# A change to a kernel

A Trainium2 kernel in Tile for eight cores. Each change is traced through the code before it is run; then its result is given, and at the end why.

## The inputs

From the reference program:

~~~python
D_MODEL = 1024
BATCH = 1
SEQ = 512
DEPTH = 1
HEAD_DIM = 64
MIX_WIDTH = D_MODEL
FOX_WIDTH = MIX_WIDTH // 2
SB_WIDTH = MIX_WIDTH - FOX_WIDTH
N_FOX_HEADS = FOX_WIDTH // HEAD_DIM
N_SB_HEADS = SB_WIDTH // HEAD_DIM
IN_PROJ_WIDTH = 3 * FOX_WIDTH + 3 * SB_WIDTH + N_FOX_HEADS
Q_BLOCK = 128
N_MEM = 256
N_XATTN_HEADS = 4
XATTN_HEAD_DIM = D_MODEL // N_XATTN_HEADS
N_GROUPS = 4
EXPERTS_PER_GROUP = 4
N_EXPERTS = N_GROUPS * EXPERTS_PER_GROUP
TOP_K_IN_GROUP = 2
D_FF_EXPERT = D_MODEL // 4
EPS = 1e-6
kernel_name = "hymba_fox_stickbreak_hmoe_layer"
_drawn_inputs = setup_float32
def setup_float32(seed: int = 0) -> dict:
    key = jax.random.key(0)
    ks = jax.random.split(key, 24)
    f32 = jnp.float32
    nrm = lambda k, shape, scale: jax.random.normal(k, shape, f32) * scale
    gain = lambda k, shape: 1.0 + 0.02 * jax.random.normal(k, shape, f32)
    L = DEPTH
    return {
        "x": jax.random.normal(ks[0], (BATCH, SEQ, D_MODEL), f32),
        "mem": jax.random.normal(ks[1], (BATCH, N_MEM, D_MODEL), f32),
        "norm_mix": gain(ks[2], (L, D_MODEL)),
        "w_in": nrm(ks[3], (L, D_MODEL, IN_PROJ_WIDTH), D_MODEL ** -0.5),
        "b_forget": 3.0 + 0.5 * jax.random.normal(ks[4], (L, N_FOX_HEADS), f32),
        "norm_fox_out": gain(ks[5], (L, FOX_WIDTH)),
        "norm_sb_out": gain(ks[6], (L, SB_WIDTH)),
        "w_out": nrm(ks[7], (L, MIX_WIDTH, D_MODEL), MIX_WIDTH ** -0.5),
        "norm_xattn": gain(ks[8], (L, D_MODEL)),
        "norm_mem": gain(ks[9], (L, D_MODEL)),
        "w_xq": nrm(ks[10], (L, D_MODEL, D_MODEL), D_MODEL ** -0.5),
        "w_xkv": nrm(ks[11], (L, D_MODEL, 2 * D_MODEL), D_MODEL ** -0.5),
        "w_xo": nrm(ks[12], (L, D_MODEL, D_MODEL), D_MODEL ** -0.5),
        "norm_ffn": gain(ks[13], (L, D_MODEL)),
        "w_router_group": nrm(ks[14], (L, D_MODEL, N_GROUPS), D_MODEL ** -0.5),
        "b_router_group": nrm(ks[15], (L, N_GROUPS), 0.01),
        "w_router_expert": nrm(ks[16], (L, D_MODEL, N_EXPERTS), D_MODEL ** -0.5),
        "b_router_expert": nrm(ks[17], (L, N_EXPERTS), 0.01),
        "w_exp_gate": nrm(ks[18], (L, N_EXPERTS, D_MODEL, D_FF_EXPERT), D_MODEL ** -0.5),
        "w_exp_up": nrm(ks[19], (L, N_EXPERTS, D_MODEL, D_FF_EXPERT), D_MODEL ** -0.5),
        "w_exp_down": nrm(ks[20], (L, N_EXPERTS, D_FF_EXPERT, D_MODEL), D_FF_EXPERT ** -0.5),
        "norm_final": gain(ks[21], (D_MODEL,)),
    }
def setup_float32(seed=0):
    import zlib
    import numpy as np
    out = dict(_drawn_inputs(seed))
    spreads = {}
    factors = {'norm_fox_out': 3.122,
     'norm_sb_out': 3.081,
     'norm_xattn': 8.0,
     'norm_mem': 8.0,
     'norm_ffn': 2.87,
     'b_router_group': 64.0,
     'b_router_expert': 6.866,
     'norm_final': 7.56}
    for name, (base, spread) in spreads.items():
        noise = np.random.default_rng([zlib.crc32(name.encode()), seed]).standard_normal(out[name].shape)
        drawn = base * np.exp(spread * noise) if base else spread * noise
        out[name] = __import__('jax').numpy.asarray(drawn.astype(out[name].dtype))
    for name, factor in factors.items():
        out[name] = (out[name] * factor).astype(out[name].dtype)
    return out
def setup_inputs():
    return {k: jnp.asarray(v).astype(jnp.bfloat16) for k, v in setup_float32(0).items()}
~~~

## The kernel

This version passes the check below. Parts that the changes do not touch are left out, as marked.

~~~python
import contextlib
import numpy as np
import ml_dtypes
import concourse.bass as bass
import concourse.tile as tile
from concourse import mybir
BF = mybir.dt.bfloat16
H16 = mybir.dt.float16
F32 = mybir.dt.float32
FR = mybir.dt.float32r
ACT = mybir.ActivationFunctionType
ALU = mybir.AluOpType
AX = mybir.AxisListType
GROUPS = [list(range(8))]
ALL8 = ("core_a", "core_b", "hbm")
PAIRS = ("core_b", "hbm", "core_a")
EPS = 1e-6
NEG = -1e30
def input_shard_spec():
    return {
        "mem": (None, ALL8, None),
        "b_forget": (None, ALL8),
        "w_xo": (None, ("core_a", "core_b"), None),
        "w_exp_gate": (None, PAIRS, None, None),
        "w_exp_up": (None, PAIRS, None, None),
        "w_exp_down": (None, PAIRS, None, None),
    }
def _tables():
    i = np.arange(128)
    r, c = i[:, None], i[None, :]
    ident = (r == c).astype(np.float32)
    mask_qk = np.where(c > r, NEG, 0.0)
    mask_kq = np.where(r > c, NEG, 0.0)
    mask_sb = np.where(r >= c, NEG, 0.0)
    ones = np.ones((128, 128))
    blk = (r // 64 == c // 64).astype(np.float32)
    tb = np.concatenate([mask_qk, mask_kq, mask_sb, ones, blk], axis=1)
    triu = np.where(r <= c, 1.0, 0.0)
    ntri = np.where(r >= c, -1.0, 0.0)
    shift = np.where(c == r + 64, 1.0, 0.0)
    tf = np.concatenate([triu, ntri, -ones, ones, shift], axis=1)
    bf = ml_dtypes.bfloat16
    upto = (r <= c)[:64, :64].astype(np.float32)
    slot = np.ones((64, 1)) * (1 + np.arange(64))[None, :]
    ts = np.concatenate([upto, slot], axis=1)
    fold = (r // 2 == c // 2).astype(np.float32)
    return ident.astype(bf), ident.astype(np.float32), tb.astype(bf), tf.astype(np.float32), ts.astype(bf), fold
def kernel(tc, ins, outs):
    nc = tc.nc
    out = outs[0]
    V, S, T, P, Y = nc.vector, nc.scalar, nc.tensor, nc.gpsimd, nc.sync
    idb_d, idf_d, tb_d, tf_d, ts_d, fold_d = (nc.inline_tensor(a, name=n) for a, n in zip(
        _tables(), ("idb_const", "idf_const", "tb_const", "tf_const", "ts_const", "fold_const")))
    ET = mybir.EngineType
    es = contextlib.ExitStack()
    with es:
        cp_ = es.enter_context(tc.sbuf_pool(name="const", bufs=1))
        wp = es.enter_context(tc.sbuf_pool(name="work", bufs=1))
        ps = es.enter_context(tc.psum_pool(name="ps", bufs=8))
        def sb(shape, dt, name, tag=None):
            return wp.tile(shape, dt, name=name, tag=tag or name)
        def cb_(shape, dt, name):
            return cp_.tile(shape, dt, name=name)
        def bank(name, shape=None, dt=F32):
            return ps.tile(shape or [128, 512], dt, name=name, tag="bank")
        @contextlib.contextmanager
        def collective(shared_outs, sems):
            with tc.collective(replica_groups=GROUPS, shared_outs=shared_outs, sems=sems) as cc:
                def send(dst, src, sem, repeat=None, rearrange=None):
                    if repeat:
                        inc = cc.remote_dma_broadcast_einops(dst, src, remote_sem=cc.sems[sem], repeat=repeat)
                    else:
                        inc = cc.remote_dma_broadcast_einops(dst, src, remote_sem=cc.sems[sem], rearrange=rearrange)
                    return lambda: cc.wait_inc(cc.sems[sem], inc, acquire=[dst])
                yield cc, send
        def mm(o, l, r, start, stop=True):
            T.matmul(o, lhsT=l, rhs=r, start=start, stop=stop, skip_group_check=True)
        epst = cb_([128, 1], F32, "epst")
        V.memset(epst[:], EPS)
        def rstd(dst, src, n, name):
            t = sb(list(dst.shape), F32, f"rstd_{name}")
            S.activation(t[:], src, ACT.Ln, scale=1.0 / n, bias=epst[0:dst.shape[0], :])
            S.activation(dst, t[:], ACT.Exp, scale=-0.5)
        LNEXP = "natural_log_exp_and_others"
# ... lines 85 to 91 left out
        S.dma_start(out=idb[:], in_=idb_d[:, :])
        ident = idb[:]
        gst0 = cb_([16, 128], BF, "gst0")
        for i, n in enumerate(["norm_mix", "norm_mem"]):
            S.dma_start(out=gst0[i * 8:(i + 1) * 8, :], in_=ins[n][0].rearrange("(k p) -> k p", p=128))
        idf = cb_([128, 128], F32, "idf")
        P.dma_start(out=idf[:], in_=idf_d[:, :])
        identF = idf[:]
        identR = idf[:].bitcast(FR)
        S.preload_act_table_set(LNEXP)
# ... lines 102 to 106 left out
        for j, base in enumerate((512, 2048, 0, 1536)):
            Y.dma_start(out=wraw[:, :, j * 64:(j + 1) * 64], in_=w_in[:, :, bass.ds(pid * 64 + base, 64)])
        Y.dma_start(out=wfr[:], in_=w_in[:, :, 3072:3080], allow_slow_non_contiguous=True)
        tb = cb_([128, 640], BF, "tb")
        Y.dma_start(out=tb[:], in_=tb_d[:, :])
        mask_qk, mask_kq, mask_sb, ones, blk = (tb[:, i * 128:(i + 1) * 128] for i in range(5))
        for j, base in enumerate((1024, 2560)):
            Y.dma_start(out=wraw[:, :, 256 + j * 64:320 + j * 64], in_=w_in[:, :, bass.ds(pid * 64 + base, 64)])
# ... lines 115 to 123 left out
        def load_late():
            Y.dma_start(out=xown[:], in_=ins["x"][0, bass.ds(pid * 64, 64), :])
            Y.dma_start(out=wkv[:, :, 128:384], in_=w_xkv[:, :, bass.ds((pid // 2) * 256 + 1024, 256)])
            Y.dma_start(out=wxo[:], in_=ins["w_xo"][0].rearrange("(k p) n -> p k n", p=128))
        wout = cb_([128, 8, 1024], BF, "wout")
        def load_wout():
            for h in range(2):
                Y.dma_start(out=wout[h * 64:h * 64 + 64, :, :], in_=ins["w_out"][0, h * 512:h * 512 + 512, :].rearrange("(k p) n -> p k n", p=64))
# ... lines 132 to 147 left out
        ms = sb([32, 1024], F32, "ms")
        qxz = sb([128, 8, 128], H16, "qxz")
        wz = cb_([128, 512], BF, "wz")
        V.memset(wz[:], 0.0)
        kk32 = sb([128, 512], F32, "kk")
        kb32 = sb([128, 512], F32, "kb")
        V.memset(kk32[64:128, :], 0.0)
        V.memset(kb32[0:64, :], 0.0)
        kk, kb_ = kk32[:].bitcast(FR), kb32[:].bitcast(FR)
        V.tensor_tensor_reduce(msq[:], mraw[:], mraw[:], 1.0, 0.0, ALU.mult, ALU.add, ssm[:])
        def keep_warm(n):
            warm = bank("warm")
            for _ in range(n):
                mm(warm[:], wz[:, 0:128], wz[:], True)
        keep_warm(9)
        g0p = bank("g0p", [128, 16], BF)
        T.transpose(g0p[:], gst0[:], ident[0:16, 0:16])
        g_mm = cb_([128, 16], F32, "g_mm")
        V.memset(va[:], 1.0)
        V.memset(vb[:], 0.0)
        V.tensor_copy(g_mm[:], g0p[:])
        g_mix, g_mem = g_mm[:, 0:8], g_mm[:, 8:16]
        S.activation(junk[:], xraw[:, 0, :], ACT.Square, accum_out=ssx[:, 0:1])
        S.activation(junk[:], xraw[:, 1, :], ACT.Square, accum_out=ssx[:, 1:2])
        rstd(rsm[:], ssm[:], 1024, "m")
        S.activation(junk[:], xraw[:, 3, :], ACT.Square, accum_out=ssx[:, 3:4])
        uT = sb([128, 8, 512], FR, "uT", "big16")
        tps = [bank(f"tp{b}", [128, 2, 512], BF) for b in range(4)]
        def x_transposes(i):
            for k in range(8):
                T.transpose(tps[k // 2][:, k % 2, i * 128:(i + 1) * 128], xraw[:, i, k * 128:(k + 1) * 128], ident)
        x_transposes(0)
        x_transposes(1)
        x_transposes(2)
        x_transposes(3)
        keep_warm(3)
        V.tensor_tensor_reduce(junk2[:], xraw[:, 2, :], xraw[:, 2, :], 1.0, 0.0, ALU.mult, ALU.add, ssx[:, 2:3])
        V.tensor_scalar(ms[:], mraw[:], rsm[:], None, op0=ALU.mult)
        mtp = bank("mtp", [128, 8, 32])
        for k in range(8):
            T.transpose(mtp[:, k, :], ms[:, k * 128:(k + 1) * 128], identF[0:32, 0:32])
        rsx = sb([128, 4], F32, "rsx")
        rsxh = sb([128, 2, 4], BF, "rsxh")
        def evict(k):
            S.activation(uT[:, k, :], tps[k // 2][:, k % 2, :], ACT.Copy, scale=g_mix[:, k:k + 1])
            V.tensor_scalar(uT[:, 4 + k, :], tps[2 + k // 2][:, k % 2, :], g_mix[:, 4 + k:5 + k], None, op0=ALU.mult)
        evict(0)
        rstd(rsx[:], ssx[:], 1024, "x")
        evict(1)
        V.tensor_copy(rsxh[:, 0], rsx[:])
# ... lines 198 to 213 left out
        KO = (0, 4, 1, 5, 2, 6, 3, 7)
        def proj(p, c0, c1, n0=0, n1=8):
            for n_ in range(n0, n1):
                k = KO[n_]
                mm(p, wf[:, k, c0:c1], uT[:, k, :], n_ == 0, n_ == 7)
        qq = sb([128, 512], FR, "qq")
        vT = sb([128, 512], FR, "vT")
# ... lines 221 to 226 left out
        for t in range(2):
            for i in range(4):
                mm(rsp[:, i * 128:(i + 1) * 128], rsxh[:, t, i:i + 1].to_broadcast([128, 128]), ident, t == 0 and i == 0)
        proj(pk[:], 0, 128, 4, 8)
        pfo = bank("pfo", [64, 8])
# ... lines 232 to 242 left out
        P.tensor_copy(wf[:, :, 256:384], wraw[:, :, 256:384])
        P.memset(qxz[:], 0.0)
        half = P.partition_id() % 2
        mnh = sb([128, 8, 128], H16, "mnh")
# ... lines 247 to 254 left out
        bneg = sb([128, 1], F32, "bneg")
        V.tensor_scalar(bneg[:], bfr[:], -1.0, None, op0=ALU.mult)
        V.tensor_copy(xown[0:1, 0:1], kk[0:1, 0:1].bitcast(F32))
        load_late()
        fps = bank("fps", [128, 4])
        mm(fps[:], identF[0:64, :], frecv[:, 0:8:2], True)
        mm(fps[:], tf[0:64, 512:640], frecv[:, 1:8:2], False)
        V.tensor_tensor(qq[:], pq[:], rsb[:], op=ALU.mult)
        V.tensor_copy(wout[0:1, 0, 0:1], qq[0:1, 0:1])
# ... lines 264 to 267 left out
        for i in (2, 3):
            V.tensor_tensor(fzx[:, i:i + 1], fzx[:, i - 1:i], fz[:, i - 1:i], op=ALU.add)
        pv = bank("pv")
        proj(pv[:], 256, 384, 0, 4)
# ... lines 272 to 275 left out
        spv = [spz[:, off[i]:off[i] + 512 - 128 * i] for i in range(4)]
        def z_mm(kb):
            mm(zt[kb], kb_[:, kb * 128:(kb + 1) * 128], qq[:, kb * 128:512], kb != 3)
            mm(zt[kb][:, 0:128], ident, mask_sb, False)
        for kb in (0, 1, 3):
            z_mm(kb)
        pc = bank("pc", [128, 4])
        mm(pc[:], triu, fz[:], True)
        mm(pc[:], onesR, fzx[:], False)
        z_mm(2)
        S.activation(spv[0], zt[0], ACT.Softplus)
        for kb in (3, 1, 2):
            S.activation(spv[kb], zt[kb], ACT.Softplus)
        S.preload_act_table_set(LNEXP)
        s1a, s1b, s1c = bank("s1a"), bank("s1b"), bank("s1c")
        s1 = [s1b[:, 384:512], s1c[:, 0:256], s1b[:, 0:384], s1a[:, 0:512]]
        SO = (3, 1, 2, 0)
# ... lines 293 to 295 left out
        for i in SO:
            mm(s1[i][:, i * 128:(i + 1) * 128], ident, mask_qk, False)
        Kf = sb([128, 8, 2, 256], H16, "Kf", "xraw")
        og = sb([128, 8, 64], F32, "og")
        VWf = sb([128, 8, 2, 512], H16, "VWf", "big16")
        Kfv = Kf[:].rearrange("p r h f -> p r (h f)")
        VWfv = VWf[:].rearrange("p r h f -> p r (h f)")
        col_b = collective([Kfv, og[:], VWfv], 3)
        cc, send = col_b.__enter__()
        mx = sb([128, 4], F32, "mx")
        nm = sb([128, 4], BF, "nm")
        cc_ = sb([128, 4], F32, "cc_")
        V.tensor_copy(cc_[:], pc[:])
        ccd = sb([128, 4, 128], FR, "ccd")
        for j in range(4):
            V.tensor_scalar(ccd[:, j], identF, cc_[:, j:j + 1], None, op0=ALU.mult)
        for i in SO:
            mm(s1[i], onesR, ccd[:, 0:i + 1].rearrange("p j t -> p (j t)"), False)
        proj(pv[:], 256, 384, 4, 8)
        for i in SO:
            V.tensor_reduce(mx[:, i:i + 1], s1[i], axis=AX.X, op=ALU.max)
        V.tensor_scalar(nm[:], mx[:], -1.0, None, op0=ALU.mult)
        V.tensor_tensor(vT[:], pv[:], rsb[:], op=ALU.mult)
        wxq = sb([128, 8, 1024], BF, "wxq")
        def load_wxq(k0, k1):
            Y.dma_start(out=wxq[:, k0:k1], in_=ins["w_xq"][0, k0 * 128:k1 * 128].rearrange("(k p) n -> p k n", p=128))
        V.tensor_copy(wxq[0:1, 0, 0:1], vT[0:1, 0:1])
        load_wxq(0, 2)
        pz = sb([128, 1280], FR, "pz")
        pzv = [pz[:, off[i]:off[i] + 512 - 128 * i] for i in range(4)]
        for kbs in ((3, 1), (2,), (0,)):
            for kb in kbs:
                mm(zt[kb], ntri, spv[kb], False)
                for k2 in range(kb + 1, 4):
                    mm(zt[kb][:, (k2 - kb) * 128:], nones, spv[k2], False)
            for kb in kbs:
                S.activation(pzv[kb], zt[kb], ACT.Exp)
        pf = sb([128, 1280], FR, "pf")
        pfv = [pf[:, off[i]:off[i] + 512 - 128 * i] for i in range(4)]
        s2 = [bank("s2") for _ in range(4)]
        def fox_p(kb):
            n = 512 - 128 * kb
            mm(s2[kb][:, 0:n], kk[:, kb * 128:(kb + 1) * 128], qq[:, kb * 128:512], True)
            mm(s2[kb][:, 0:128], ident, mask_kq, False)
            for i in range(kb, 4):
                mm(s2[kb][:, (i - kb) * 128:(i - kb + 1) * 128], nm[:, i:i + 1].to_broadcast([128, 128]), ident, False)
            S.activation(pfv[kb], s2[kb][:, 0:n], ACT.Exp, bias=cc_[:, kb:kb + 1])
        fox_p(0)
        vtp = bank("vtp", [128, 4, 128])
        for i in range(4):
            mm(vtp[:, i, :], vT[:, i * 128:(i + 1) * 128], identR, i == 0)
        var = va[:].bitcast(FR)
        vbr = vb[:].bitcast(FR)
        V.tensor_copy(vb[:, :, 64:128], vtp[:, :, 64:128])
        V.tensor_copy(va[:, :, 0:64], vtp[:, :, 0:64])
        for kb in range(1, 4):
            fox_p(kb)
        oT = sb([128, 8, 64], F32, "oT")
        oTf = oT[:].rearrange("p a b -> p (a b)")
        po = bank("po")
        pob = bank("pob")
        for kb in range(4):
            mm(pob[:, kb * 128:512], vbr[:, kb, :], pzv[kb], kb == 0)
        V.tensor_copy(oTf[64:128, :], pob[64:128, :])
        for kb in range(4):
            mm(po[:, kb * 128:512], var[:, kb, :], pfv[kb], kb == 0)
        rden = sb([64, 512], F32, "rden")
        halves = (slice(0, 256), slice(256, 512))
        for cs in halves:
            S.activation(rden[:, cs], po[64:128, cs], ACT.Ln)
        for cs in halves:
            S.activation(rden[:, cs], rden[:, cs], ACT.Exp, scale=-1.0)
            V.tensor_tensor(oTf[0:64, cs], po[0:64, cs], rden[:, cs], op=ALU.mult)
        wait_o = send(og[:], oT[:], 1, rearrange="R p S t -> S p R t")
        V.tensor_copy(wxq[0:1, 2, 0:1], oTf[0:1, 511:512])
        for k0 in (2, 4, 6):
            load_wxq(k0, k0 + 2)
        wait_o()
        hb = [bank("ha", [128, 4, 64]), bank("hb", [128, 4, 64])]
        def hc(c):
            return hb[c // 4][:, c % 4, :]
        for c in range(8):
            mm(hc(c), xown[:, c * 128:(c + 1) * 128], ident[0:64, 0:64], c % 4 == 0)
        gps = bank("gps", [128, 32], BF)
        G = cb_([128, 32], F32, "G")
        T.transpose(gps[:], gstage[:], ident[0:32, 0:32])
        V.tensor_copy(G[:], gps[:])
        g_xat, g_ffn, g_fin, g_o = (G[:, i * 8:(i + 1) * 8] for i in range(4))
        pvt = bank("pvt", [128, 2, 128])
        for d in range(2):
            for k in range(8):
                mm(pvt[:, d, :], wkv[:, k, 128 + d * 128:256 + d * 128], mnh[:, k, :], d == 0 and k == 0)
        vt = sb([128, 2, 128], H16, "vt")
        V.tensor_copy(vt[:], pvt[:])
        pkm = bank("pkm", [128, 256])
        n_mm = 0
        for k in range(8):
            for t in range(2):
# ... lines 394 to 396 left out
        osq = sb([128, 8, 64], BF, "osq", "rsb")
        S.activation(osq[:, 0:4], og[:, 0:4], ACT.Square)
        V.tensor_tensor(osq[:, 4:8], og[:, 4:8], og[:, 4:8], op=ALU.mult)
        V.tensor_copy(khl[:, 0, :], pkm[:])
# ... lines 401 to 408 left out
        rso = sb([128, 64], F32, "rso")
        rstd(rso[:], pso[:], 512, "o")
        vw = sb([128, 2, 512], H16, "vw")
        for j in range(2):
# ... lines 413 to 417 left out
        wait_v()
        col_b.__exit__(None, None, None)
        wr = cb_([128, 8, 20], BF, "wr")
        rb = cb_([64, 20], BF, "rb")
        wg = cb_([128, 2, 8, 256], BF, "wg")
        wu = cb_([128, 2, 8, 256], BF, "wu")
# ... lines 424 to 427 left out
        on32 = sb([128, 8, 64], F32, "on32", "qq")
        for kh in (slice(0, 4), slice(4, 8)):
            V.tensor_tensor(onh[:, kh], t1[:, kh], rsob[:, kh], op=ALU.mult)
        P.tensor_tensor(on32[:], t1[:], rsob, op=ALU.mult)
        V.tensor_tensor(onl[:], on32[:], onh[:], op=ALU.subtract)
        V.tensor_copy(wr[0:1, 0, 0:1], onh[0:1, 0, 0:1])
        Y.dma_start(out=wr[:, :, 0:4], in_=ins["w_router_group"][0].rearrange("(k p) n -> p k n", p=128), allow_slow_non_contiguous=True)
        Y.dma_start(out=wr[:, :, 4:20], in_=ins["w_router_expert"][0].rearrange("(k p) n -> p k n", p=128), allow_slow_non_contiguous=True)
        Y.dma_start(out=rb[:, 0:4], in_=ins["b_router_group"][:, :].to_broadcast([64, 4]))
        Y.dma_start(out=rb[:, 4:20], in_=ins["b_router_expert"][:, :].to_broadcast([64, 16]))
        ts = cb_([64, 128], BF, "ts")
        upto, slotno = ts[:, 0:64], ts[:, 64:128]
        Y.dma_start(out=ts[:], in_=ts_d[:, :])
        fold = sb([128, 128], F32, "fold", "junk2")
# ... lines 442 to 446 left out
        def load_gu(e):
            Y.dma_start(out=wg[:, e], in_=ins["w_exp_gate"][0, e].rearrange("(k p) n -> p k n", p=128))
            Y.dma_start(out=wu[:, e], in_=ins["w_exp_up"][0, e].rearrange("(k p) n -> p k n", p=128))
        load_gu(0)
        def out_mm(a, k0, k1):
            for c in range(8):
                for k in range(k0, k1):
                    mm(hc(c), wout[:, k, c * 128:(c + 1) * 128], a[:, k, :], False)
        out_mm(onh, 0, 4)
        out_mm(onh, 4, 8)
# ... lines 457 to 461 left out
        for b in range(2):
            sl = slice(4 * b, 4 * b + 4)
            gxb = g_xat[:, sl].unsqueeze(2).to_broadcast([128, 4, 64])
            V.tensor_tensor(hxh[:, sl, :], hb[b][:], gxb, op=ALU.mult)
            V.tensor_tensor(hx32[:, sl, :], hb[b][:], gxb, op=ALU.mult)
            S.activation(sq2[:, sl, :], hb[b][:], ACT.Square)
            V.tensor_tensor(hxl[:, sl, :], hx32[:, sl, :], hxh[:, sl, :], op=ALU.subtract)
        pxq = [bank("pxqa", [128, 4, 64]), bank("pxqb", [128, 4, 64])]
        def xq(half, a, k0, k1, first=False):
            for c in range(4):
                for k in range(k0, k1):
                    cc = 4 * half + c
                    mm(pxq[half][:, c, :], wxq[:, k, cc * 128:(cc + 1) * 128], a[:, k, :], first and c == 0 and k == 0)
        xq(0, hxh, 0, 4, True)
        xq(1, hxh, 0, 4, True)
        xq(0, hxh, 4, 8)
        pss2 = bank("pss2", [128, 64])
        for c in range(8):
            mm(pss2[:], ones, sq2[:, c, :], c == 0, c == 7)
        xq(0, hxl, 0, 8)
        xq(1, hxh, 4, 8)
        xq(1, hxl, 0, 8)
        rsx2 = sb([128, 64], F32, "rsx2")
        rstd(rsx2[:], pss2[:], 1024, "2")
        rsx3 = sb([128, 64], F32, "rsx3")
        V.tensor_scalar(rsx3[:], rsx2[:], 0.0625, None, op0=ALU.mult)
        V.tensor_copy(wg[0:1, 1, 0, 0:1], rsx3[0:1, 0:1])
        load_gu(1)
        qx32 = sb([128, 8, 64], F32, "qx32", "qx32")
        qxl = sb([128, 8, 64], H16, "qxl")
        rs3b = rsx3[:].unsqueeze(1).to_broadcast([128, 4, 64])
        pl = bank("pl", [128, 2, 256])
        plt = [bank("plt0", [128, 2, 2, 64]), bank("plt1", [128, 2, 2, 64])]
        started = [False, False]
        for hf in range(2):
            sl = slice(4 * hf, 4 * hf + 4)
            qz = qxz[:, sl, hf * 64:hf * 64 + 64]
            V.tensor_tensor(qz, pxq[hf][:], rs3b, op=ALU.mult)
            V.tensor_tensor(qx32[:, sl, :], pxq[hf][:], rs3b, op=ALU.mult)
            V.tensor_tensor(qxl[:, sl, :], qx32[:, sl, :], qz, op=ALU.subtract)
            for par in range(2):
                for d in range(2):
                    c = 2 * (2 * hf + par) + d
                    mm(pl[:, par, :], qxz[:, c, :], Kf[:, c, 0, :], hf == 0 and par == 0 and d == 0)
        for hf in range(2):
            for kt, lo in ((0, 0), (1, 0), (0, 1)):
                for par in range(2):
                    for j in range(2):
                        for d in range(2):
                            c = 2 * (2 * hf + par) + d
                            q_ = qxl[:, c, :] if lo else qxz[:, c, hf * 64:hf * 64 + 64]
                            mm(plt[par][:, j, hf, :], Kf[:, c, kt, j * 128:(j + 1) * 128], q_, not started[par])
                            started[par] = True
        xmx = sb([128, 2], F32, "xmx")
        V.tensor_reduce(xmx[:], pl[:], axis=AX.X, op=ALU.max)
        xnm = sb([128, 2], BF, "xnm")
        V.tensor_scalar(xnm[:], xmx[:], -1.0, None, op0=ALU.mult)
        wrf = sb([128, 8, 20], F32, "wrf")
        V.tensor_copy(wrf[:], wr[:])
        pxt = sb([128, 2, 2, 128], H16, "pxt")
        pxn = sb([128, 2, 2, 128], H16, "pxn")
        rxd = sb([128, 2, 128], F32, "rxd")
        for par in range(2):
            for j in range(2):
                mm(plt[par][:, j].rearrange("p a b -> p (a b)"), xnm[:, par:par + 1].to_broadcast([128, 128]), ident, False)
            S.activation(pxt[:, par], plt[par][:].rearrange("p j a b -> p j (a b)"), ACT.Exp)
        pxd = [bank("pxd0", [128, 128]), bank("pxd1", [128, 128])]
        for par in range(2):
            for j in range(2):
                mm(pxd[par][:], ones, pxt[:, par, j, :], j == 0, j == 1)
            S.activation(rxd[:, par], pxd[par][:], ACT.Ln)
            S.activation(rxd[:, par], rxd[:, par], ACT.Exp, scale=-1.0)
            V.tensor_tensor(pxn[:, par], pxt[:, par], rxd[:, par].unsqueeze(1).to_broadcast([128, 2, 128]), op=ALU.mult)
        keep_warm(2)
        def vw_mm(par, half):
            for c in range(4 * half, 4 * half + 4):
                for hf in range(2):
                    for j in range(2):
                        mm(hc(c), VWf[:, 2 * (2 * hf + par) + j, half, (c % 4) * 128:(c % 4) * 128 + 128],
                           pxn[:, par, j, hf * 64:hf * 64 + 64], False)
        vw_mm(0, 0)
        vw_mm(0, 1)
        vw_mm(1, 0)
        vw_mm(1, 1)
        CAP = 32
        ug = sb([128, 2, 8, 4, CAP], BF, "ug", "w12")
        gtall = sb([128, 8, 2 * CAP], BF, "gtall", "pf")
        yrecv = sb([128, 4, 8, 2, CAP], BF, "yrecv", "t8a")
        big = sb([128, 2, 2048], BF, "big", "big16")
        usend = big[:, 0].rearrange("p (h m g k s) -> p h m g k s", h=2, m=2, g=4, k=4)
        ysend = big[:, 1].rearrange("p (q r c t) -> p q r c t", q=4, r=8, c=2)
        second = sb([128, 4096], BF, "second", "xraw")
        ug2 = second[:, 0:2048].rearrange("p (h r k t) -> p h r k t", h=2, r=8, k=4)
        gtall2 = second[:, 2048:2048 + 8 * (2 * CAP)].rearrange("p (r f) -> p r f", r=8)
        yrecv2 = sb([128, 4, 8, 2, CAP], BF, "yrecv2", "wraw")
# ... lines 557 to 559 left out
        ysm = sb([128, 8, 128], BF, "ysm", "t1")
        ofg = sb([128, 8, 512], BF, "ofg", "wxq")
        rsg = sb([128, 8], F32, "rsg")
        flg = sb([128, 8], F32, "flg")
        col_c = collective([t.rearrange(d) for t, d in (
            (ug[:], "p h r k t -> p (h r k t)"), (gtall[:], "p r f -> p (r f)"), (yrecv[:], "p q r c t -> p (q r c t)"),
            (yrecv2[:], "p q r c t -> p (q r c t)"), (ofg[:], "p r d -> p (r d)"))] + [second[:], rsg[:], flg[:]], 11)
        CC, send = col_c.__enter__()
        def batch(sem):
            incs, dsts = [], []
            def send_(dst, src, _, rearrange=None, repeat=None):
                kw = dict(rearrange=rearrange) if rearrange else dict(repeat=repeat)
                incs.append(CC.remote_dma_broadcast_einops(dst, src, remote_sem=CC.sems[sem], **kw))
                dsts.append(dst)
                return lambda: None
            return send_, lambda: CC.wait_inc(CC.sems[sem], sum(incs), acquire=dsts)
        h3g = sb([128, 8, 64], F32, "h3g", "vb")
        h3 = sb([128, 4, 64, 2], F32, "h3", "va")
        sq3 = sb([128, 8, 64], BF, "sq3")
        for b in range(2):
            sl = slice(4 * b, 4 * b + 4)
            V.tensor_tensor(h3g[:, sl, :], hb[b][:], g_ffn[:, sl].unsqueeze(2).to_broadcast([128, 4, 64]), op=ALU.mult)
            S.activation(sq3[:, sl, :], hb[b][:], ACT.Square)
        prt = bank("prt", [64, 32])
        for b in range(2):
            for k in range(4 * b, 4 * b + 4):
                mm(prt[:, 0:20], h3g[:, k, :], wrf[:, k, :], k == 0)
            for c in range(4 * b, 4 * b + 4):
                mm(prt[:, 20:21], sq3[:, c, :], ones[:, 0:1], False)
        ptok = [bank("ptok0", [64, 512]), bank("ptok1", [64, 512])]
        for k in range(8):
            T.transpose(ptok[k // 4][:, (k % 4) * 128:(k % 4) * 128 + 128], h3g[:, k, :], identF)
        for b in range(2):
            S.copy(h3[:, :, :, b], hb[b][:])
        rs3 = sb([64, 1], F32, "rs3")
        rstd(rs3[:], prt[:, 20:21], 1024, "3")
        lg = sb([64, 20], F32, "lg")
        V.scalar_tensor_tensor(lg[:], prt[:, 0:20], rs3[:], rb[:], ALU.mult, ALU.add)
        utok = sb([64, 1024], BF, "utok", "kb")
        S.mul(utok[:, 0:512], ptok[0][:], rs3[:])
        S.mul(utok[:, 512:1024], ptok[1][:], rs3[:])
        gm = sb([64, 1], F32, "gm")
        V.tensor_reduce(gm[:], lg[:, 0:4], axis=AX.X, op=ALU.max)
        ingr = sb([64, 4], BF, "ingr")
        V.tensor_scalar(ingr[:], lg[:, 0:4], gm[:], None, op0=ALU.is_ge)
        outgr = sb([64, 4], BF, "outgr")
        V.tensor_scalar(outgr[:], lg[:, 0:4], gm[:], 512.0, op0=ALU.is_lt, op1=ALU.mult)
        pos = bank("pos", [128, 8])
        mm(pos[:, 4:8], ones[0:64, :], ingr[:], True)
        mm(pos[0:64, 0:4], upto, ingr[:], False)
        mm(pos[0:64, 0:4], ident[0:64, 0:64], outgr[:], False)
        htok = [bank("htok0", [128, 256]), bank("htok1", [128, 256])]
        hq = [htok[q // 2][:, (q % 2) * 128:(q % 2) * 128 + 128] for q in range(4)]
        def residual(c):
            mm(hq[c], h3[:, c].rearrange("p a b -> p (a b)"), identF, c % 2 == 0)
        residual(0)
        residual(1)
        sel = sb([64, 2, 4, CAP], BF, "sel")
        def select(t, src):
            V.tensor_tensor(sel[:, t], slotno[:, t * CAP:(t + 1) * CAP].unsqueeze(1).to_broadcast([64, 4, CAP]),
                            src.unsqueeze(2).to_broadcast([64, 4, CAP]), op=ALU.is_equal)
            return sel[:, t].rearrange("p g s -> p (g s)")
        sel0 = select(0, pos[0:64, 0:4])
        cm = sb([128, 1], F32, "cm")
        V.tensor_reduce(cm[:], pos[:, 4:8], axis=AX.X, op=ALU.max)
        send(flg[:].unsqueeze(2), cm[:], 10, repeat="R p f -> S p R f")()
        posm = sb([64, 4], F32, "posm")
        V.tensor_copy(posm[:], pos[0:64, 0:4])
        gmn = sb([64, 1], F32, "gmn")
        V.tensor_scalar(gmn[:], gm[:], -1.0, None, op0=ALU.mult)
        gpen = sb([64, 4], F32, "gpen")
        V.tensor_scalar(gpen[:], lg[:, 0:4], gm[:], NEG, op0=ALU.is_lt, op1=ALU.mult)
        el = sb([64, 16], F32, "el")
        V.tensor_tensor(el[:].rearrange("p (g e) -> p g e", g=4), lg[:, 4:20].rearrange("p (g e) -> p g e", g=4),
                        gpen[:].unsqueeze(2).to_broadcast([64, 4, 4]), op=ALU.add)
        t8 = sb([64, 8], F32, "t8")
        V.max(t8[:], el[:])
        n1 = sb([64, 1], F32, "n1")
        V.tensor_scalar(n1[:], t8[:, 0:1], -1.0, None, op0=ALU.mult)
        def gather(sl, ug, send, mid=None):
            for h in range(2):
                for m in range(2):
                    gu = bank("gu", [128, 4, 4, CAP])
                    for k in range(4):
                        mm(gu[:, k].rearrange("p g s -> p (g s)"), utok[:, (4 * h + k) * 128:(4 * h + k) * 128 + 128], sl, k == 0)
                    (V.tensor_copy if m else S.copy)(usend[:, h, m].rearrange("p g k s -> p k g s"), gu[:])
                if mid and h == 0:
                    mid()
                send(ug[:, h].rearrange("p r k t -> p r (k t)"), usend[:, h].rearrange("p m g k s -> p (m g) (k s)"), h,
                     rearrange="R p S f -> S p R f")()
        fl = sb([1, 1], F32, "fl")
        fli = sb([1, 1], mybir.dt.int32, "fli")
        def longest_list():
            V.tensor_reduce(fl[:], flg[0:1, :], axis=AX.X, op=ALU.max)
            V.tensor_copy(fli[:], fl[:])
        gather(sel0, ug, send, longest_list)
# ... lines 656 to 659 left out
        residual(3)
        keep_warm(2)
        ge = sb([64, 4], F32, "ge")
        gs = sb([64, 1], F32, "gs")
        S.activation(ge[:], lg[:, 0:4], ACT.Exp, bias=gmn[:], accum_out=gs[:])
        ee = sb([64, 16], F32, "ee")
        S.activation(ee[:], el[:], ACT.Exp, bias=n1[:])
        e2 = sb([64, 1], F32, "e2")
        S.activation(e2[:], t8[:, 1:2], ACT.Exp, bias=n1[:])
        def gate_weights():
            den = sb([64, 1], F32, "den")
            V.tensor_scalar(den[:], e2[:], 1.0, gs[:], op0=ALU.add, op1=ALU.mult)
            rdn = sb([64, 1], F32, "rdn")
            V.reciprocal(rdn[:], den[:])
# ... lines 674 to 677 left out
            gi = sb([64, 4], F32, "gi")
            V.tensor_reduce(gi[:], eg[:].rearrange("p (g e) -> p e g", g=4), axis=AX.X, op=ALU.add)
            gib = sb([64, 4], BF, "gib")
            V.tensor_copy(gib[:], gi[:])
            return gib
        def gates(gib, sl, gtall, send):
            pg_ = bank("pg_", [128, 2, 2, 4, CAP])
            for x in range(4):
                mm(pg_[:, x // 2, x % 2].rearrange("p g s -> p (g s)"), gib[:, x:x + 1].to_broadcast([64, 128]), sl, x == 0)
            for m in range(2):
                V.tensor_copy(gsend[:, m, :, 0:2 * CAP].rearrange("p g (e s) -> p e g s", e=2), pg_[:, m])
            send(gtall, gsend[:].rearrange("p m g f -> p (m g) f"), 2, rearrange="R p S f -> S p R f")()
        def sel_spread(t):
            sx = sb([64, 2, 4, 2, CAP], BF, "selx")
            V.memset(sx[:], 0.0)
            for a in range(2):
                V.tensor_copy(sx[:, a, :, a], sel[:, t])
            return sx
        def sel_tokens(sx, name):
            pst = bank("pst", [128, 2, 2, 64], BF)
            for a in range(2):
                for gp in range(2):
                    T.transpose(pst[:, gp, a], sx[:, a, 2 * gp:2 * gp + 2].rearrange("p g a s -> p (g a s)"), ident[0:64, 0:64])
            st = sb([128, 2, 128], BF, name)
            V.tensor_copy(st[:].rearrange("p g (t a) -> p g a t", a=2), pst[:])
            return st
        def ffn_mm(p, w, e, f, h, ug=ug):
            for k in range(4):
                mm(p[:], w[:, e, 4 * h + k, f * 128:(f + 1) * 128], ug[:, h, :, k, :], h == 0 and k == 0, h == 1 and k == 3)
        def silu(e, f, pg):
            sg = sgall[:, 2 * e + f, :].rearrange("p (r s) -> p r s", r=8)
            S.activation(sg, pg[:], ACT.Silu)
        def gated(e, f, pu, gtall=gtall):
            i = 2 * e + f
            sg = sgall[:, i, :].rearrange("p (r s) -> p r s", r=8)
            V.tensor_tensor(sg, sg, gtall[:, :, e * CAP:(e + 1) * CAP], op=ALU.mult)
            V.tensor_tensor(hidall[:, i], pu[:], sg, op=ALU.mult)
        def ffn(e, f, ug=ug, gtall=gtall):
            pg, pu = bank("pg", [128, 8, CAP]), bank("pu", [128, 8, CAP])
            for p, w in ((pg, wg), (pu, wu)):
                for h in range(2):
                    ffn_mm(p, w, e, f, h, ug)
                if w is wg:
                    silu(e, f, pg)
            gated(e, f, pu, gtall)
# ... lines 723 to 736 left out
        def slots(q, yr):
            yp = bank("yp", [128, 2, 128])
            for gp in range(2):
                for m in range(2):
                    r = 4 * m + 2 * gp
                    mm(yp[:, gp], yr[:, q, r:r + 2].rearrange("p r c t -> p (r c t)"), ident, gp == 0 and m == 0)
            (S.copy if q in (1, 2) else V.tensor_copy)(ysm[:, 2 * q:2 * q + 2], yp[:])
        def scatter(q, st):
            for a in range(2):
                mm(hq[q], st[:, a], ysm[:, 2 * q + a], False)
        longest = nc.values_load(fli[0:1, 0:1], min_val=0, max_val=64)
        with tc.If(longest > CAP):
# ... lines 749 to 785 left out
        down(3, 1, yrecv, send)
        ofu = sb([128, 512], BF, "ofu", "rden")
        ofv = [ofg[:, :, q * 128:(q + 1) * 128] for q in range(4)]
        sqf = sb([128, 512], BF, "sqf")
# ... lines 790 to 792 left out
        def square(b, h, qs):
            cb = slice(qs[0] * 128, qs[-1] * 128 + 128)
            S.activation(sqf[:, cb], h, ACT.Square, accum_out=ssf[:, b:b + 1])
        def final(h, qs):
            cb = slice(qs[0] * 128, qs[-1] * 128 + 128)
            V.tensor_tensor(ofu[:, cb], h, gfb_[:, cb], op=ALU.mult)
            for q in qs:
                incs.append(CC.remote_dma_broadcast_einops(ofv[q], ofu[:, q * 128:(q + 1) * 128], remote_sem=CC.sems[7], repeat="R p f -> S p R f"))
# ... lines 801 to 830 left out
~~~

## The check

Each version is built for the chip and then run in the instruction-level simulator with its race detector on. The run must end, and the outputs must be finite and agree with the reference within bounds. A version can fail by a data race, a semaphore race, a deadlock, NaN or inf, wrong values, a read of memory that it has not written, or a refusal by the build. The simulator fills memory that was never written with NaN and refuses most reads of bytes that still belong to an earlier tile. Tile gives a tile its slot at its first write; tiles of one tag take their slots in the order in which the code first writes them, while other ready work may be reordered; a deadlock over slots is found when the kernel is built.

## Change 1, to the kernel above

~~~diff
--- before.py
+++ after.py
@@ -40,8 +40,9 @@
     shift = np.where(c == r + 64, 1.0, 0.0)
     tf = np.concatenate([triu, ntri, -ones, ones, shift], axis=1)
     bf = ml_dtypes.bfloat16
-    upto = (r <= c)[:64, :64].astype(np.float32)
+    upto = ((r <= c) - 256.0 * (r == c))[:64, :64]
     slot = np.ones((64, 1)) * (1 + np.arange(64))[None, :]
+    slot = slot - 256
     ts = np.concatenate([upto, slot], axis=1)
     fold = (r // 2 == c // 2).astype(np.float32)
     return ident.astype(bf), ident.astype(np.float32), tb.astype(bf), tf.astype(np.float32), ts.astype(bf), fold
@@ -352,20 +353,21 @@
             fox_p(kb)
         oT = sb([128, 8, 64], F32, "oT")
         oTf = oT[:].rearrange("p a b -> p (a b)")
-        po = bank("po")
+        po = [bank("po0", [128, 256]), bank("po1", [128, 256])]
         pob = bank("pob")
         for kb in range(4):
             mm(pob[:, kb * 128:512], vbr[:, kb, :], pzv[kb], kb == 0)
         V.tensor_copy(oTf[64:128, :], pob[64:128, :])
-        for kb in range(4):
-            mm(po[:, kb * 128:512], var[:, kb, :], pfv[kb], kb == 0)
+        for h in range(2):
+            for kb in range(2 * h + 2):
+                c0 = max(kb * 128, h * 256)
+                mm(po[h][:, c0 - h * 256:], var[:, kb, :], pfv[kb][:, c0 - kb * 128:h * 256 + 256 - kb * 128], kb == 0)
         rden = sb([64, 512], F32, "rden")
-        halves = (slice(0, 256), slice(256, 512))
-        for cs in halves:
-            S.activation(rden[:, cs], po[64:128, cs], ACT.Ln)
-        for cs in halves:
+        for h in range(2):
+            cs = slice(h * 256, h * 256 + 256)
+            S.activation(rden[:, cs], po[h][64:128, :], ACT.Ln)
             S.activation(rden[:, cs], rden[:, cs], ACT.Exp, scale=-1.0)
-            V.tensor_tensor(oTf[0:64, cs], po[0:64, cs], rden[:, cs], op=ALU.mult)
+            V.tensor_tensor(oTf[0:64, cs], po[h][0:64, :], rden[:, cs], op=ALU.mult)
         wait_o = send(og[:], oT[:], 1, rearrange="R p S t -> S p R t")
         V.tensor_copy(wxq[0:1, 2, 0:1], oTf[0:1, 511:512])
         for k0 in (2, 4, 6):
@@ -490,7 +492,7 @@
         qx32 = sb([128, 8, 64], F32, "qx32", "qx32")
         qxl = sb([128, 8, 64], H16, "qxl")
         rs3b = rsx3[:].unsqueeze(1).to_broadcast([128, 4, 64])
-        pl = bank("pl", [128, 2, 256])
+        pl = [bank("pl0", [128, 256]), bank("pl1", [128, 256])]
         plt = [bank("plt0", [128, 2, 2, 64]), bank("plt1", [128, 2, 2, 64])]
         started = [False, False]
         for hf in range(2):
@@ -502,37 +504,46 @@
             for par in range(2):
                 for d in range(2):
                     c = 2 * (2 * hf + par) + d
-                    mm(pl[:, par, :], qxz[:, c, :], Kf[:, c, 0, :], hf == 0 and par == 0 and d == 0)
-        for hf in range(2):
-            for kt, lo in ((0, 0), (1, 0), (0, 1)):
-                for par in range(2):
-                    for j in range(2):
-                        for d in range(2):
-                            c = 2 * (2 * hf + par) + d
-                            q_ = qxl[:, c, :] if lo else qxz[:, c, hf * 64:hf * 64 + 64]
-                            mm(plt[par][:, j, hf, :], Kf[:, c, kt, j * 128:(j + 1) * 128], q_, not started[par])
-                            started[par] = True
+                    mm(pl[par][:], qxz[:, c, :], Kf[:, c, 0, :], hf == 0 and d == 0)
         xmx = sb([128, 2], F32, "xmx")
-        V.tensor_reduce(xmx[:], pl[:], axis=AX.X, op=ALU.max)
         xnm = sb([128, 2], BF, "xnm")
-        V.tensor_scalar(xnm[:], xmx[:], -1.0, None, op0=ALU.mult)
-        wrf = sb([128, 8, 20], F32, "wrf")
-        V.tensor_copy(wrf[:], wr[:])
+        for par in range(2):
+            V.tensor_reduce(xmx[:, par:par + 1], pl[par][:], axis=AX.X, op=ALU.max)
+            V.tensor_scalar(xnm[:, par:par + 1], xmx[:, par:par + 1], -1.0, None, op0=ALU.mult)
         pxt = sb([128, 2, 2, 128], H16, "pxt")
         pxn = sb([128, 2, 2, 128], H16, "pxn")
         rxd = sb([128, 2, 128], F32, "rxd")
-        for par in range(2):
+        pxd = [None, None]
+        def plt_mm(par, kt, lo):
+            for hf in range(2):
+                for j in range(2):
+                    for d in range(2):
+                        c = 2 * (2 * hf + par) + d
+                        q_ = qxl[:, c, :] if lo else qxz[:, c, hf * 64:hf * 64 + 64]
+                        mm(plt[par][:, j, hf, :], Kf[:, c, kt, j * 128:(j + 1) * 128], q_, not started[par])
+                        started[par] = True
+        def exps(par):
             for j in range(2):
                 mm(plt[par][:, j].rearrange("p a b -> p (a b)"), xnm[:, par:par + 1].to_broadcast([128, 128]), ident, False)
             S.activation(pxt[:, par], plt[par][:].rearrange("p j a b -> p j (a b)"), ACT.Exp)
-        pxd = [bank("pxd0", [128, 128]), bank("pxd1", [128, 128])]
-        for par in range(2):
+        def dens(par):
+            pxd[par] = bank(f"pxd{par}", [128, 128])
             for j in range(2):
                 mm(pxd[par][:], ones, pxt[:, par, j, :], j == 0, j == 1)
             S.activation(rxd[:, par], pxd[par][:], ACT.Ln)
             S.activation(rxd[:, par], rxd[:, par], ACT.Exp, scale=-1.0)
             V.tensor_tensor(pxn[:, par], pxt[:, par], rxd[:, par].unsqueeze(1).to_broadcast([128, 2, 128]), op=ALU.mult)
-        keep_warm(2)
+        for kt, lo in ((0, 0), (1, 0), (0, 1)):
+            plt_mm(0, kt, lo)
+        exps(0)
+        plt_mm(1, 0, 0)
+        plt_mm(1, 1, 0)
+        dens(0)
+        plt_mm(1, 0, 1)
+        exps(1)
+        dens(1)
+        wrf = sb([128, 8, 20], F32, "wrf")
+        V.tensor_copy(wrf[:], wr[:])
         def vw_mm(par, half):
             for c in range(4 * half, 4 * half + 4):
                 for hf in range(2):
@@ -602,12 +613,9 @@
         V.tensor_reduce(gm[:], lg[:, 0:4], axis=AX.X, op=ALU.max)
         ingr = sb([64, 4], BF, "ingr")
         V.tensor_scalar(ingr[:], lg[:, 0:4], gm[:], None, op0=ALU.is_ge)
-        outgr = sb([64, 4], BF, "outgr")
-        V.tensor_scalar(outgr[:], lg[:, 0:4], gm[:], 512.0, op0=ALU.is_lt, op1=ALU.mult)
         pos = bank("pos", [128, 8])
-        mm(pos[:, 4:8], ones[0:64, :], ingr[:], True)
-        mm(pos[0:64, 0:4], upto, ingr[:], False)
-        mm(pos[0:64, 0:4], ident[0:64, 0:64], outgr[:], False)
+        mm(pos[0:64, 0:4], upto, ingr[:], True)
+        mm(pos[:, 4:8], ones[0:64, :], ingr[:], False)
         htok = [bank("htok0", [128, 256]), bank("htok1", [128, 256])]
         hq = [htok[q // 2][:, (q % 2) * 128:(q % 2) * 128 + 128] for q in range(4)]
         def residual(c):
~~~

### Trace

1. Diff inventory.
 - `_tables`: `upto` gets a new diagonal and `slot` is shifted by -256. Both are columns of `ts` (bf16, [64,128]).
 - `po` becomes two tiles of tag "bank", with new loop bounds. `halves` is dropped, and the Ln, Exp and multiply run per half.
 - `pl` becomes two tiles of tag "bank". `xmx`/`xnm` are filled one column at a time.
 - The `plt` loops become `plt_mm`, `exps` and `dens`. `pxd` tiles are made inside `dens`, `keep_warm(2)` goes, and `wrf` moves later.
 - `outgr` and its matmul go. The two remaining `pos` matmuls swap order and swap start flags.

2. Table values. `upto[r,c]` is 1 for r<c, 1-256=-255 for r==c and 0 for r>c. `slot` runs 1-256=-255 to 64-256=-192. All are integers of magnitude at most 256, so bf16 holds them exactly. Take a token that is the n-th of its group: n-1 earlier members give n-1, the diagonal gives -255, and the sum is n-256. Slot index n-1 holds n-256, so they match. A token outside the group gets only its count of earlier members, 0..63, which never equals a negative slot number. So the 512 penalty of `outgr` is no longer needed. `select` compares with `is_equal` and works for both windows of 32 slots. Other uses of `posm` or `outgr` in left-out lines cannot be seen.

3. `po` loops by hand.
 - h=0, kb=0: c0=0, out `po[0][:, 0:]`, moving `pfv[0][:, 0:256]`.
 - h=0, kb=1: c0=128, out columns 128:256, moving `pfv[1][:, 0:128]`.
 - h=1, kb=0: c0=256, out 0:256, moving 256:512.
 - h=1, kb=1: moving 128:384.
 - h=1, kb=2: moving 0:256.
 - h=1, kb=3: c0=384, out 128:256, moving 0:128.
 
 Widths agree on every trip. The start matmul of each half covers all 256 columns and, with `var[:, 0, :]`, all 128 partitions. The two halves are separate tiles, hence separate banks, so the second start cannot clear the first half's bits. All six causal products are present.

4. Readers of `po`. Ln reads `po[h][64:128, :]` into `rden[:, cs]`, Exp works in place, and the multiply reads `po[h][0:64, :]`: [64,256] everywhere, with one PSUM input. `oTf[0:64, cs]` covers 0:256 and 256:512 before the send. The probe `oTf[0:1, 511:512]` is written by h=1. Nothing is missing.

5. Bank slots there. First writes run `s2`/`vtp`, `pob`, `po0`, `po1`, `ha`, `hb`. The last readers of `s2` and `vtp` stand earlier in the code, and `pob` is read by the copy just before `po0`. One extra live bank does not make a cycle on the printed lines.

6. `pl`. For hf=0, par=0, d=0 the flag is True into bank `pl0`; for par=1, d=0 it is True into `pl1`. At hf=1 it is False for both. Each bank has one start over [128,256], and `qxz[:, c, :]` has 128 columns, so all four quadrants are cleared. Each reduce reads 256 columns and writes one `xmx` column, and the scalar op writes the matching `xnm` column. `exps(par)` reads exactly `xnm[:, par:par + 1]`, already written.

7. `plt`. Order: `plt_mm(0,…)` three times, `exps(0)`, `plt_mm(1,0,0)`, `plt_mm(1,1,0)`, `dens(0)`, `plt_mm(1,0,1)`, `exps(1)`, `dens(1)`. For each par the (kt, lo) set is (0,0),(1,0),(0,1), as before, with 8 matmuls each. `started[0]` and `started[1]` each give one start on a 128-partition output. `qxz` and `qxl` are complete for both hf before `plt_mm`. `dens(0)` reads `pxt[:, 0]` after `exps(0)`, and `pxn` is whole after `dens(1)`.

8. Slots in that stretch. During the `pl` loop: `ha`, `hb`, `pxqa`, `pxqb`, `pl0`, `pl1` are six. Later, at worst, `ha`, `hb`, `pl0`, `pl1`, `plt0`, `plt1`, `pxd0`, `pxd1` are eight, and the `pl` tiles are released by reduces that precede everything here. No cycle. `keep_warm(2)` fed nobody. `wrf` is written before its first printed reader, the `prt` matmuls.

9. The `pos` swap. First now: `mm(pos[0:64, 0:4], upto, ingr[:], True)`. Second: `mm(pos[:, 4:8], ones[0:64, :], ingr[:], False)`. Does the start cover what the second writes? The PSUM page of the Trainium skill states that a start matmul clears the written-bits of its bank only on the quadrants it writes, here partitions 0–63. The second writes 0–127, so in quadrants 2 and 3 the bits are whatever the bank's earlier tenants left. Before the change, `mm(pos[:, 4:8], …, True)` ran first and cleared all four quadrants.

10. What state do those quadrants hold? `ha` and `hb` are held until the `h3` copies, so until then the other tiles share six slots. The tiles before `pos` are `pxqa`, `pxqb`, `pss2`, `pl0`, `pl1`, `plt0`, `plt1`, `pxd0`, `pxd1`, `prt`, `ptok0`, `ptok1`. The last three are 64 partitions high and leave quadrants 2 and 3 alone. Each of the others wrote columns 4:8 on all 128 partitions in fp32, setting those bits. So whichever of the recently used banks `pos` receives, the bits of columns 4–7 in partitions 64–127 are expected set. The second matmul then adds to an earlier tile's numbers there, which means reading them.

11. Does that reach an output? `V.tensor_reduce(cm[:], pos[:, 4:8], …)` takes all 128 partitions and `cm` is sent whole. But `longest_list` reads only `flg[0:1, :]`, and partition 0 lies in a cleared quadrant: columns 4:8 there have clear bits after the first matmul (it set only columns 0:4), so they are overwritten with true counts. Values in the printed consumers therefore stay right; the spoiled partitions end in unused rows of `flg`. The stale numbers are finite scores or sums, so NaN is not expected.

12. The remaining effect is the read itself. The check refuses reads of bytes that still belong to an earlier tile and follows the written-bits. An accumulate with a set bit uses the old contents of partitions 64–127, and `pos` has not written them. Whether the refusal covers the accumulate's implicit read is the one uncertainty. No edge closes it: semaphores order the previous tenant's last read, but do not clear bits.

13. Weighing. The tables, the halves of `po`, the split `pl` and the reordered softmax hold. The only fault found is the `pos` start flag: 64 partitions cleared, 128 accumulated. It does not depend on a rare schedule, and is harmless in value on the printed lines. The forecast is a refused read of another tile's data at the second `pos` matmul, with a pass as the alternative if the accumulate is not treated as a read.

Verdict before the run: it reads memory that it has not written, or goes out of bounds (chance of passing: 30 in 100).

### Result

The version read memory that it had not written, or went out of bounds.

~~~text
concourse.bass_interp.WorkerFailure: Worker process crashed during simulation: 2 (exit code 1), 4 (exit code 1), 5 (exit code 1), 6 (exit code 1), 7 (exit code 1), 8 (exit code 1)
Worker 2 raised RuntimeError: Attempt to read data for psum tensor pos_1120 (id: 50) accessed memory that's potentially conflicting with
- pxd0_967 (line 66, id: 45)
(The other workers' errors are in this exception's `raised`, and on stderr.)
~~~

## Why change 1 failed

Another version passed the same check. Against the failing version (the hunks that bear on the fault; 2 others are left out):

~~~diff
--- before.py
+++ after.py
@@ -589,33 +589,35 @@
         sq3 = sb([128, 8, 64], BF, "sq3")
         for b in range(2):
             sl = slice(4 * b, 4 * b + 4)
+            S.activation(sq3[:, sl, :], hb[b][:], ACT.Square)
             V.tensor_tensor(h3g[:, sl, :], hb[b][:], g_ffn[:, sl].unsqueeze(2).to_broadcast([128, 4, 64]), op=ALU.mult)
-            S.activation(sq3[:, sl, :], hb[b][:], ACT.Square)
         prt = bank("prt", [64, 32])
-        for b in range(2):
-            for k in range(4 * b, 4 * b + 4):
-                mm(prt[:, 0:20], h3g[:, k, :], wrf[:, k, :], k == 0)
-            for c in range(4 * b, 4 * b + 4):
-                mm(prt[:, 20:21], sq3[:, c, :], ones[:, 0:1], False)
-        ptok = [bank("ptok0", [64, 512]), bank("ptok1", [64, 512])]
+        for c in range(8):
+            mm(prt[:, 20:21], sq3[:, c, :], ones[:, 0:1], c == 0)
+        rs3 = sb([64, 1], F32, "rs3")
+        rstd(rs3[:], prt[:, 20:21], 1024, "3")
+        prl = bank("prl", [64, 32])
         for k in range(8):
-            T.transpose(ptok[k // 4][:, (k % 4) * 128:(k % 4) * 128 + 128], h3g[:, k, :], identF)
+            mm(prl[:, 0:20], h3g[:, k, :], wrf[:, k, :], k == 0)
         for b in range(2):
             S.copy(h3[:, :, :, b], hb[b][:])
-        rs3 = sb([64, 1], F32, "rs3")
-        rstd(rs3[:], prt[:, 20:21], 1024, "3")
+        ptok = [bank("ptok0", [64, 512]), bank("ptok1", [64, 512])]
+        def token_rows(b):
+            for k in range(4):
+                T.transpose(ptok[b][:, k * 128:k * 128 + 128], h3g[:, 4 * b + k, :], identF)
+            S.mul(utok[:, b * 512:b * 512 + 512], ptok[b][:], rs3[:])
         lg = sb([64, 20], F32, "lg")
-        V.scalar_tensor_tensor(lg[:], prt[:, 0:20], rs3[:], rb[:], ALU.mult, ALU.add)
+        V.scalar_tensor_tensor(lg[:], prl[:, 0:20], rs3[:], rb[:], ALU.mult, ALU.add)
         utok = sb([64, 1024], BF, "utok", "kb")
-        S.mul(utok[:, 0:512], ptok[0][:], rs3[:])
-        S.mul(utok[:, 512:1024], ptok[1][:], rs3[:])
+        token_rows(0)
         gm = sb([64, 1], F32, "gm")
         V.tensor_reduce(gm[:], lg[:, 0:4], axis=AX.X, op=ALU.max)
         ingr = sb([64, 4], BF, "ingr")
         V.tensor_scalar(ingr[:], lg[:, 0:4], gm[:], None, op0=ALU.is_ge)
         pos = bank("pos", [128, 8])
-        mm(pos[0:64, 0:4], upto, ingr[:], True)
-        mm(pos[:, 4:8], ones[0:64, :], ingr[:], False)
+        mm(pos[:, 4:8], ones[0:64, :], ingr[:], True)
+        mm(pos[0:64, 0:4], upto, ingr[:], False)
+        token_rows(1)
         htok = [bank("htok0", [128, 256]), bank("htok1", [128, 256])]
         hq = [htok[q // 2][:, (q % 2) * 128:(q % 2) * 128 + 128] for q in range(4)]
         def residual(c):
~~~

The fault is the swapped start in the `pos` bank. `mm(pos[0:64, 0:4], upto, ingr[:], True)` now runs first, and by the PSUM page of the Trainium skill it clears written-bits only in the quadrants it writes, partitions 0–63. `mm(pos[:, 4:8], ones[0:64, :], ingr[:], False)` then writes partitions 0–127. In 64–127 the bits of columns 4–7 are still set by an earlier tenant, so that matmul adds, and an add reads the old contents.

The message names the tenant: `pxd0`, [128, 128], which wrote those columns on every partition. `prt`, `ptok0` and `ptok1` are 64 partitions high and could not clear the upper half. The message names the tensors, not the instruction; the second matmul is the likely reader.

The repair again starts with `mm(pos[:, 4:8], ones[0:64, :], ingr[:], True)`, which clears all four quadrants, and then sends the `upto` product with False onto clear bits. That is a cure, and the order that protected the original kernel.

On a chip (not run) the skill page's rule means stale sums in partitions 64–127 without an error. The printed consumer `flg[0:1, :]` uses only partition 0, whose bits were cleared, so on the printed lines no output suffers.

The trace in hindsight. The forecast was right. Steps 9 and 10 decided it: a start on 64 partitions, an accumulate on 128, with bits left set by a full-height tile; step 10 lists `pxd0` among those tiles, and the message names it. Step 12's doubt, whether the refusal covers the implicit read of an accumulate, is settled by the result in favour of a refusal, with the second matmul as the likely reader. Step 11's "unused rows of `flg`" rests on the printed lines; readers in left-out lines cannot be excluded, and the run stopped before showing any value.

To carry over. When matmuls that share one PSUM bank are reordered, check that the one with the start flag writes every 32-partition quadrant that the later ones without it write. A start on 64 partitions leaves the bits of quadrants 2 and 3 to the bank's earlier tile.
